# A change to a kernel

A Trainium2 kernel in raw Bass. Each change is traced through the code before it is run; then its result is given, and at the end why.

## The inputs

From the reference program:

~~~python
D_MODEL = 1024
BATCH = 1
SEQ = 256
DEPTH = 2
GRID_W = 64
CTX_LEN = 256
MIX_HALF = D_MODEL // 2
RET_HEADS = 4
RET_DV = MIX_HALF // RET_HEADS
RET_DK = RET_DV // 2
RET_DECAY_BASE = 5
GLA_HEADS = 4
GLA_DV = MIX_HALF // GLA_HEADS
GLA_DK = GLA_DV // 2
GLA_GATE_RANK = 16
GLA_GATE_TAU = 16.0
SCAN_CHUNK = 64
RET_QK = RET_HEADS * RET_DK
RET_V = RET_HEADS * RET_DV
GLA_QK = GLA_HEADS * GLA_DK
GLA_V = GLA_HEADS * GLA_DV
EVEN_SPLITS = (RET_QK, RET_QK, RET_V, RET_V, GLA_QK, GLA_QK, GLA_V, GLA_V, 2 * GLA_GATE_RANK)
EVEN_PROJ = 2 * RET_QK + 2 * RET_V + 2 * GLA_QK + 2 * GLA_V + 2 * GLA_GATE_RANK
ATT_HEAD_DIM = 64
ATT_Q_HEADS = D_MODEL // ATT_HEAD_DIM
ATT_GROUP = 4
ATT_KV_HEADS = ATT_Q_HEADS // ATT_GROUP
WINDOW = 128
ATT_BLOCK = 128
ATT_QW = ATT_Q_HEADS * ATT_HEAD_DIM
ATT_KVW = ATT_KV_HEADS * ATT_HEAD_DIM
ATT_PROJ = ATT_QW + 2 * ATT_KVW
ROPE_BASE = 10000.0
D_FF = 4 * D_MODEL
DEEPNORM_ALPHA = (2.0 * DEPTH) ** 0.25
LN_EPS = 1e-5
RMS_EPS = 1e-6
def setup_inputs(seed=0):
    out = dict(first_inputs(seed))
    for name, value in second_inputs(seed + 1).items():
        if name != "x":
            out[name + "_2"] = value
    return out
def setup_inputs(seed=0):
    import zlib
    import numpy as np
    out = dict(_drawn_inputs(seed))
    spreads = {}
    factors = {'ev_gla_gk_b': 8.0,
     'ev_gla_norm_g': 8.0,
     'od_sink': 8.0,
     'norm1_g_2': 4.004,
     'norm2_g_2': 7.382,
     'lb_logits_2': 7.178,
     'rec_out_g_2': 8.0,
     'q_norm_g_2': 8.0,
     'k_norm_g_2': 8.0,
     'idx_k_norm_g_2': 6.263,
     'idx_k_norm_b_2': 7.14,
     'attn_out_g_2': 8.0,
     'b_rg_2': 8.0,
     'b_re_2': 28.753}
    for name, (base, spread) in spreads.items():
        noise = np.random.default_rng([zlib.crc32(name.encode()), seed]).standard_normal(out[name].shape)
        drawn = base * np.exp(spread * noise) if base else spread * noise
        out[name] = __import__('jax').numpy.asarray(drawn.astype(out[name].dtype))
    for name, factor in factors.items():
        out[name] = (out[name] * factor).astype(out[name].dtype)
    return out
~~~

## The kernel

This version passes the check below. Parts that the changes do not touch are left out, as marked.

~~~python
from contextlib import ExitStack
import numpy as np
import concourse.bass as bass
from concourse import mybir
ALU = mybir.AluOpType
ACT = mybir.ActivationFunctionType
AX = mybir.AxisListType
F32 = mybir.dt.float32
I32 = mybir.dt.int32
P = 128
D = 1024
KC = D // P
T = 256
# ... lines 14 to 19 left out
RING = 4
# ... lines 21 to 110 left out
UP_ROWS = {(1, "s4"): 2, (2, "11"): 3, (3, "11"): 4, (3, "s4"): 5, (4, "s1"): 6, (5, "11"): 7, (6, "11"): 8,
           (7, "11"): 9, (7, "s4"): 10}
UP_PRODUCTS = ("11", "12", "s1", "s2", "s4", "s3", "22")
# ... lines 114 to 123 left out
PRODUCTS = ("11", "12", "s4", "s1", "s2", "s3", "22")
def vectors(l):
    return 2 if l < 2 else 1
def slot_of(i):
    return (i + 3) % RING
# ... lines 129 to 139 left out
def weight_stream():
# ... lines 141 to 147 left out
    up0 = [("up0", 0), ("mod1", 2), ("mod1", 3), ("up0", 1)]
    for c in range(2, 7):
        up0 += [("mod1", c + 2), ("up0", c)]
    up0 += [("mod1", 9), ("mod1", 10), ("up0", 7), ("mod1", 11)]
    return ([("mod0", c) for c in MOD_FIRST] + with_mods("ev_in", 7) + part("mod1", 0, 2) + part("out0", 0, 2)
            + up0 + part("down0", 0, 16) + [("od_qkv", c) for c in (2, 0, 1)]
            + part("out1", 0, 2) + with_mods("up1", 8) + part("down1", 0, 8)
            + [("w_in", c) for c in W_IN_ORDER] + part("out2", 0, 2))
def build(nc, I, out):
    STREAM = weight_stream()
    load_no = {key: n for n, key in enumerate(STREAM)}
# ... lines 159 to 165 left out
    with ExitStack() as ctx:
        def sb(name, shape, dt=F32):
            return ctx.enter_context(nc.sbuf_tensor(name, shape, dt))
        def sem(name):
            return ctx.enter_context(nc.semaphore(name))
        psum = ctx.enter_context(nc.psum_tensor("psum", [P, BANKS, 512], F32))
        wring = sb("wring", [P, RING, KC, 512])
# ... lines 173 to 176 left out
        lnb = sb("lnb", [P, 2, D])
# ... lines 178 to 215 left out
        up_t1, up_t2 = (region(lnb[:, :, :].rearrange("p a b -> p (a b)"), 1024 * a, 4, T) for a in range(2))
# ... lines 217 to 367 left out
        w13_ring = [wring[:, 2 * a:2 * a + 2, :, :] for a in range(2)]
# ... lines 369 to 386 left out
        w_landed = [sem(f"w_landed{s}") for s in range(RING)]
# ... lines 388 to 431 left out
        x_ready = sem("x_ready")
        roped = sem("roped")
        lg_full = sem("lg_full")
        negm_ready = sem("negm_ready")
        sink_ready = sem("sink_ready")
        e_ready = sem("e_ready")
        eT_full = sem("eT_full")
        eT_by_act = sem("eT_by_act")
        eT_by_dve = sem("eT_by_dve")
        rden_ready = sem("rden_ready")
        rates_full = sem("rates_full")
        rates_kept = sem("rates_kept")
        o_full = sem("o_full")
        y_made = sem("y_made")
        xn_ready = sem("xn_ready")
        lf_ready = sem("lf_ready")
        aqk_ready = sem("aqk_ready")
        ik_ready = sem("ik_ready")
        diff_ready = sem("diff_ready")
        edec_ready = sem("edec_ready")
        ql_ready = sem("ql_ready")
        kl_ready = sem("kl_ready")
        neg2_ready = sem("neg2_ready")
        e2_ready = sem("e2_ready")
        mix_ready = sem("mix_ready")
        final_ready = sem("final_ready")
        amat_zero = sem("amat_zero")
        kln_ready = sem("kln_ready")
        rfs_ready = sem("rfs_ready")
        sexp_ready = sem("sexp_ready")
        sc_ready = sem("sc_ready")
        lbd_ready = sem("lbd_ready")
        lbs_ready = sem("lbs_ready")
        sg_ready = sem("sg_ready")
        ind_ready = sem("ind_ready")
        slots_ready = sem("slots_ready")
        table_ready = sem("table_ready")
        blank_ready = sem("blank_ready")
        blank_out = sem("blank_out")
        x_spread = sem("x_spread")
        xs_in = [sem(f"xs_in{a}") for a in range(2)]
        xs_turned = sem("xs_turned")
        hs_ready = sem("hs_ready")
        w13_in = [sem(f"w13_in{a}") for a in range(3)]
        w2_in = [sem(f"w2_in{a}") for a in range(3)]
        up_done = sem("up_done")
        he_ready = sem("he_ready")
        he_turned = sem("he_turned")
        heT_ready = sem("heT_ready")
        down_done = sem("down_done")
        asum_ready = sem("asum_ready")
        wt_ready = sem("wt_ready")
        wt1_used = sem("wt1_used")
        wt2_used = sem("wt2_used")
        wt4_used = sem("wt4_used")
# ... lines 487 to 492 stand in the diff
        h_ready = sem("h_ready")
        ysb_ready = sem("ysb_ready")
        y_stored = [sem(f"y_stored{a}") for a in range(3)]
        pick_ready = sem("pick_ready")
        pick_turned = sem("pick_turned")
        late_ready = sem("late_ready")
        first_ready = sem("first_ready")
        late_added = sem("late_added")
        yg_in = [sem(f"yg_in{t}") for t in range(2)]
        route_ready = sem("route_ready")
        route_exp = sem("route_exp")
        rates = []
        slot_free = {}
        def att_bank(n):
            return psum[:, ATT_BANKS[n], :]
        def att_pair(j):
            return psum[:, ATT_BANKS[2 * j]:ATT_BANKS[2 * j] + 2, :]
        ROWS_DMAS = 9
        L2_DMAS = 8
        bank_no = {}
        full_no = {}
        def full(name):
            return full_no[name] + 1
        def step_no(l, p, s):
            return FIRST_STEP[l] + DOWN_STEPS * p + s
        def step_place(n):
            l = 1 if n >= FIRST_STEP[1] else 0
            return l, (n - FIRST_STEP[l]) // DOWN_STEPS, (n - FIRST_STEP[l]) % DOWN_STEPS
        def product_of(name, n):
            return product_full, len(PRODUCTS) * (n // DOWN_STEPS) + PRODUCTS.index(name) + 1
        def used(name, n):
            if n % DOWN_STEPS == DOWN_STEPS - 1:
                return product_of(name, n)
            sem_of = {"s1": wt1_used, "s2": wt2_used, "22": wt4_used}[name]
            return sem_of, (DOWN_STEPS - 1) * (n // DOWN_STEPS) + n % DOWN_STEPS + 1
        def tile_columns(l, t):
            return slice((t - (X0 if l else 0)) * P, (t - (X0 if l else 0) + 1) * P)
        def hidden(l, s, half):
            at = 8 * (s // 2) + 2 * (s % 2) + 4 * half
            return slice(at, at + 2)
        def hidden_ready(l, s):
# ... lines 534 to 539 stand in the diff
        def rows_of_half(s, half):
            at = 2 * (s % 2) + 4 * half
            return slice(at, at + 2)
        def down_key(l, p, s, cols):
            return f"down{l}", 8 * p + 2 * (s // 2) + cols
        def bank(name):
            return psum[:, bank_no[name] % BANKS, :]
        def freed(name):
            return bank_freed[bank_no[name] % BANKS]
        def moved(name):
            return freed(name), bank_no[name] // BANKS + 1
        def bank_of(name, n):
            return bank(name).rearrange("p (a n) -> p a n", a=n)
        PARTS = {"mlp0c": (0, 1, 1, 0, 2, 2), "mlp0x": (0, 1, 0, T, 2, 2), "mix1c": (1, 0, 1, 0, 2, 3), "mix1x": (1, 0, 0, T, 2, 3),
                 "mlp1a": (1, 1, 0, 0, 1, 3), "mlp1b": (1, 1, 0, P, 1, 3), "mix2a": (2, 0, 0, 0, 1, 4), "mix2b": (2, 0, 0, P, 1, 4),
                 "moea": (2, 1, 0, 0, 1, 4), "moeb": (2, 1, 0, P, 1, 4)}
        def shift_of(part, k):
            l, half, v = PARTS[part][:3]
            return modp[:, 0, k:k + 1] if (l, half) == (2, 1) else modc[:, l, 24 * half + k, v:v + 1]
        def scale_of(part, k):
            l, half, v = PARTS[part][:3]
            return modp[:, 1, k:k + 1] if (l, half) == (2, 1) else modc[:, l, 24 * half + 8 + k, v:v + 1]
        def banks_of(part):
            return range(KC if part == "mix0" else KC * PARTS[part][4] // 4)
        LEADS = {"0c": (0, T, 2), "0x": (T, 2 * T, 2), "1a": (0, P, 4), "1b": (P, 2 * P, 4)}
        block = ctx.enter_context(nc.Block())
        @block.tensor
        def _(pe):
            count, fulls = [0], [0]
            def claim(name, summed=False):
                i = count[0]
                count[0] += 1
                assert name not in bank_no
                bank_no[name] = i
                if not summed:
                    full_no[name] = fulls[0]
                    fulls[0] += 1
                if i >= BANKS:
                    pe.wait_ge(bank_freed[i % BANKS], i // BANKS)
                return psum[:, i % BANKS, :]
            def weights(key):
                i = load_no[key]
                pe.wait_ge(w_landed[slot_of(i)], 16 * (i // RING + 1))
                return wring[:, slot_of(i), :, :]
            def mm(o, a, b, first=True, last=True):
                return nc.tensor.matmul(o, a, b, start=first, stop=last)
            def turn(o, a):
                n = a.shape[0]
                return nc.tensor.transpose(o, a, ident[0:n, 0:n])
            def mod_rows():
                pe.wait_ge(vec32_ready, 1)
                for i, c in enumerate(MOD_FIRST):
                    w = weights(("mod0", c))
# ... lines 593 to 608 left out
            def sum_rows(chunk):
# ... lines 610 to 614 left out
                slot_free[load_no[(f"mod{l}", m)]] = [(mod_summed, done)]
# ... lines 616 to 639 left out
            def release(key):
                slot_free[load_no[key]] = [(bank_full, fulls[0])]
# ... lines 642 to 660 left out
                    last = mm(o[:, 0:hi - lo], w[:, k, f * P:(f + 1) * P], hT[:, k, lo:hi], k == 0, k == KC - 1)
                last.then_inc(bank_full, 1)
            def tokens(name, w, t, width=512, at=0, chunk=None):
                sum_rows(chunk)
                o = claim(name)
                for k in range(KC):
                    last = mm(o[:, 0:width], hT[:, k, t * P:(t + 1) * P], w[:, k, at:at + width], k == 0, k == KC - 1)
                last.then_inc(bank_full, 1)
            def out_project(l, y, tiles, between=None):
                for t in tiles:
                    n = t if l == 0 else t - X0
                    if l != 1:
                        pe.wait_ge(*moved(f"yT{l}{n}0"))
                        pe.wait_ge(*moved(f"yT{l}{n}1"))
                    for c in range(2):
                        if c == 1 and between is not None:
                            between()
                        w = weights((f"out{l}", c))
                        o = claim(f"out{l}{c}{t}")
                        for k in range(KC):
                            last = mm(o, y[:, k, n * P:(n + 1) * P], w[:, k, :], k == 0, k == KC - 1)
                        last.then_inc(bank_full, 1)
                        if t == NT - 1:
                            release((f"out{l}", c))
            def turn_y(l, src, t, n):
                for b in range(2):
                    o = claim(f"yT{l}{t}{b}")
                    for j in range(4):
                        k = 4 * b + j
                        last = turn(o[:, j * P:(j + 1) * P], src[:, n, k * P:(k + 1) * P])
                    last.then_inc(bank_full, 1)
            def lead(part):
                lo, hi, per = LEADS[part]
                w = weights((f"up{part[0]}", 0))
                for b in range(4 // per):
                    o = claim(f"up{part}{b}")
                    for j in range(per):
                        f = b * per + j
                        for k in range(KC):
                            last = mm(o[:, j * (hi - lo):(j + 1) * (hi - lo)], w[:, k, f * P:(f + 1) * P], hT[:, k, lo:hi],
                                      k == 0, k == KC - 1)
                    last.then_inc(bank_full, 1)
            def up_slot(c):
                w = weights(("up0", c))
                low, high = w[:, 0:4, :], w[:, 4:8, :]
                weight = {"11": low[:, :, 0:T], "12": high[:, :, 0:T], "s1": up_t1, "s2": up_t2, "s4": high[:, :, T:2 * T],
                          "s3": low[:, :, T:2 * T], "22": high[:, :, 0:T]}
                token = {"11": hT[:, 0:4, 0:T], "12": hT[:, 4:8, 0:T], "s1": up_s[0], "s2": up_s[1], "s4": up_s[3],
                         "s3": up_s[2], "22": hT[:, 4:8, T:2 * T]}
                banks = {}
                for name in UP_PRODUCTS:
                    if (c, name) in UP_ROWS:
# ... lines 713 to 732 stand in the diff
                        banks[at] = claim(f"up0{c}{at}", True)
                    for j in range(2):
                        for k in range(4):
                            last = nc.tensor.matmul(banks[at][:, j * T:(j + 1) * T], weight[name][:, k, j * P:(j + 1) * P],
                                                    token[name][:, k, :], start=new and j == 0 and k == 0,
                                                    stop=j == 1 and k == 3, skip_group_check=True)
                    last.then_inc(up_full, 1)
                slot_free[load_no[("up0", c)]] = [up_product("22", c)]
            def up_project(l, n):
                release((f"up{l}", 0))
                for c in range(1, 8):
                    w = weights((f"up{l}", c))
                    for f in range(4):
                        features(f"up{l}{4 * c + f}", w, f, 0, n, due(f"up{l}", c, f))
                    release((f"up{l}", c))
            def down_step(l, p, s, outs, names):
                n = step_no(l, p, s)
                a, b = (tile_columns(l, t) for t in DOWN_PAIRS[l][p])
                w0, w1 = (wring[:, slot_of(load_no[down_key(l, p, s, c)]), :, :] for c in range(2))
                h, sums = h1s[l], asum[:, n % 2]
                for name in names:
                    if s == 0:
                        outs[name] = claim(f"down{l}{p}{name}", True)
                    if name == "11":
                        if s % 2 == 0:
                            weights(down_key(l, p, s, 0))
                        if p == 0:
                            pe.wait_ge(*hidden_ready(l, s))
                        left, right = h[:, hidden(l, s, 0), a], w0[:, rows_of_half(s, 0), :]
                    elif name == "12":
                        left, right = h[:, hidden(l, s, 1), a], w0[:, rows_of_half(s, 1), :]
                    elif name == "s4":
                        if s % 2 == 0:
                            weights(down_key(l, p, s, 1))
                        pe.wait_ge(asum_ready, n + 1)
                        left, right = sums[:, 2], w1[:, rows_of_half(s, 1), :]
                    elif name == "s1":
                        pe.wait_ge(wt_ready, 4 * n + 1)
                        left, right = sums[:, 0], wt1[l]
                    elif name == "s2":
                        pe.wait_ge(wt_ready, 4 * n + 3)
                        left, right = sums[:, 1], wt2[l]
                    elif name == "s3":
                        pe.wait_ge(wt_ready, 4 * n + 2)
                        left, right = h[:, hidden(l, s, 0), b], w1[:, rows_of_half(s, 0), :]
                    else:
                        pe.wait_ge(wt_ready, 4 * n + 4)
                        left, right = h[:, hidden(l, s, 1), b], wt4[l][s % len(wt4[l])]
                    for j in range(2):
                        last = mm(outs[name], left[:, j, :], right[:, j, :], s == 0 and j == 0, s == DOWN_STEPS - 1 and j == 1)
                    if s == DOWN_STEPS - 1:
                        last.then_inc(product_full, 1)
                    elif name == "s1":
# ... lines 786 to 790 left out
                if s % 2 == 1:
                    slot_free[load_no[down_key(l, p, s, 0)]] = [used("s2", n), (wt_ready, 4 * n + 4)]
                    slot_free[load_no[down_key(l, p, s, 1)]] = [used("22", n)]
# ... lines 794 to 921 left out
            pe.wait_ge(x_ready, 2)
# ... lines 923 to 927 left out
            pe.wait_ge(x_ready, 4)
# ... lines 929 to 933 left out
            release(("up0", 0))
# ... lines 935 to 945 left out
            pe.wait_ge(x_ready, 6)
# ... lines 947 to 979 left out
            pe.wait_ge(x_ready, 8)
# ... lines 981 to 1054 left out
            def turn_first():
                pe.wait_ge(x_ready, 9)
# ... lines 1057 to 1060 left out
            pe.wait_ge(x_ready, 10)
# ... lines 1062 to 1334 left out
        def _(sp):
# ... lines 1336 to 1358 left out
            for i, key in enumerate(STREAM):
                if i >= RING:
                    for wait in slot_free[i - RING]:
                        sp.wait_ge(*wait)
                src = source(key)
                sp.dma_start(wring[:, slot_of(i), :, 0:src.shape[1]],
                             src.rearrange("(k p) n -> p k n", p=P)).then_inc(w_landed[slot_of(i)], 16)
            def by_halves(w):
                return w.rearrange("p (h c) n -> p h c n", h=2)
            def load_up(e):
                if e < 2:
                    for w in range(2):
                        for wait in slot_free[len(STREAM) + 2 * e + w - RING]:
# ... lines 1372 to 1397 left out
                        sp.dma_start(w13_spill[:, w, k:k + 4],
                                     src[0, bass.ds(e, 1)].rearrange("a (p k) n -> p (a k) n", p=P)[:, k:k + 4],
                                     cond=needed).then_inc(w13_in[2], 16)
            def load_spill_down(n):
                e, needed = spill_expert(n)
                if n > 0:
                    sp.wait_ge(down_done, AT[NEXP + n - 1] + 1)
                sp.dma_start(by_halves(w2_spill), I["w2_2"][0, bass.ds(e, 1)].rearrange("a (h p c) n -> p (a h) c n", h=2, c=2),
                             cond=needed).then_inc(w2_in[2], 16)
            load_up(0)
            load_down(0)
            load_up(1)
            load_down(1)
            load_spill_up(0)
            load_spill_down(0)
            for k in range(SPILLS):
                load_up(2 * k + 2)
                if 0 < k:
                    load_spill_down(k)
                load_up(2 * k + 3)
                load_down(2 * k + 2)
                if k + 1 < SPILLS:
                    load_spill_up(k + 1)
                load_down(2 * k + 3)
        @block.gpsimd
        def _(pool):
            steps = [0]
            def step(ins):
                steps[0] += 1
                ins.then_inc(pool_step, 1)
                pool.wait_ge(pool_step, steps[0])
            step(nc.gpsimd.memset(gkw[0:33, :], 0.0))
            nc.gpsimd.memset(lrT[32:33, :], 1.0).then_inc(gkw_ready, 1)
            pool.dma_start(gkw[0:16, 0:256], I["ev_gla_gk_w"][0, 0]).then_inc(mix0_in, 16)
            pool.dma_start(gkw[16:32, 256:512], I["ev_gla_gk_w"][0, 1]).then_inc(mix0_in, 16)
            pool.dma_start(gkw[32:33, :], I["ev_gla_gk_b"].rearrange("a b c -> a (b c)")).then_inc(mix0_in, 16)
            pool.dma_start(normg, I["ev_gla_norm_g"].to_broadcast([P, P])).then_inc(mix0_in, 16)
            pool.dma_start(theta, I["ev_ret_theta"].rearrange("a b c -> a (b c)").to_broadcast([P, 8])).then_inc(mix0_in, 16)
            pool.dma_start(sinkb, I["od_sink"].to_broadcast([P, 16])).then_inc(sink_in, 16)
            pool.wait_ge(gkw_ready, 1)
            step(nc.gpsimd.memset(half_neg, -0.5))
            roots = [0]
            def inverse_roots(aps):
                for a in aps:
                    roots[0] += 1
                    pool.wait_ge(rate_ready, roots[0])
                    nc.gpsimd.tensor_tensor(a, a, half_neg[:, 0:a.shape[1]], ALU.pow).then_inc(rate_done, 1)
            def norm_vectors(n, s, v):
                pool.wait_ge(s, v)
                l, j = n // 2, n % 2
                pool.dma_start(lnb[:, 0, :], I["ln_g"][l, j:j + 1, :].to_broadcast([P, D])).then_inc(ln_in, 16)
                pool.dma_start(lnb[:, 1, :], I["ln_b"][l, j:j + 1, :].to_broadcast([P, D])).then_inc(ln_in, 16)
# ... lines 1450 to 1455 stand in the diff
            pool.wait_ge(blank_ready, 1)
            pool.dma_start(x_slots.rearrange("(g p) n -> p g n", p=P),
                           tmp[:, 0:D].unsqueeze(1).to_broadcast([P, GROUPS, D])).then_inc(blank_out, 16)
            pool.dma_start(y_slots[(NEXP - LATE) * SLOTS:NEXP * SLOTS, :], tmp[:, 0:D]).then_inc(blank_out, 16)
            norm_vectors(2, x_ready, 8)
            pool.dma_start(rope.rearrange("p a b -> p (a b)"), I["const_rope"]).then_inc(rope_in, 16)
            inverse_roots([lnr] * 2)
            for at, vec in ((0, "idx_k_norm_g_2"), (HD, "idx_k_norm_b_2")):
                pool.dma_start(ikn[:, at:at + HD], I[vec].to_broadcast([P, HD])).then_inc(ikn_in, 16)
            norm_vectors(3, x_ready, 10)
            def column(vec):
                return I[vec].rearrange("a d -> d a")
            inverse_roots([lnr] * 2)
            inverse_roots([lnr] * 2)
            pool.wait_ge(x_ready, 12)
            for dst, src in ((relb[0:NBUCKET, :], I["rel_bias_2"]), (hot[0:NBUCKET, :], I["const_buckets"])):
                pool.dma_start(dst, src).then_inc(rel_loaded, 16)
            for dst, src in (
                (gcol[0:HD, 0:1], column("q_norm_g_2")), (gcol[HD:P, 0:1], column("q_norm_g_2")),
                (gcol[0:HD, 1:2], column("k_norm_g_2")), (gcol[HD:P, 1:2], column("k_norm_g_2")),
                (wr[:, :, 0:4], I["w_rg_2"][0].rearrange("(p k) n -> p k n", p=P)),
                (wr[:, :, 4:20], I["w_re_2"][0].rearrange("(p k) n -> p k n", p=P)),
                (brr[:, 0:4], I["b_rg_2"].to_broadcast([P, 4])), (brr[:, 4:20], I["b_re_2"].to_broadcast([P, NEXP])),
            ):
                pool.dma_start(dst, src).then_inc(l2_in, 16)
            for part in ("mix2a", "mix2b"):
                for b in banks_of(part):
                    pool.wait_ge(*moved(f"xT{part}{b}"))
            pool.dma_start(levels, I["const_levels"]).then_inc(lev_in, 16)
            inverse_roots([lnr] * 2)
            nc.gpsimd.memset(amat, 0.0).then_inc(amat_zero, 1)
            pool.wait_ge(*moved("rel"))
            pool.dma_start(rel_scratch, relE[0:8, 0:2 * T - 1]).then_inc(rel_out, 16)
            pool.wait_ge(rel_out, 16)
            def bias_tile(i):
                pool.dma_start(biasT[i], bass.AP(tensor=rel_scratch.tensor, offset=P,
                                                 ap=[[1, P], [2 * T - 1, 8], [1, KEYS[i]]])).then_inc(rel_in[i], 16)
            bias_tile(0)
            pool.dma_start(rowg[:, 0, :], I["rec_out_g_2"].to_broadcast([P, 512])).then_inc(rowg_in, 16)
            pool.dma_start(rowg[:, 1, :], I["attn_out_g_2"].to_broadcast([P, 512])).then_inc(rowg_in, 16)
            pool.wait_ge(modc_ready, 4)
            for j in range(2):
                pool.dma_start(modp_scratch[j].rearrange("(k p) -> p k", p=P), modc[:, 2, 24 + 8 * j:32 + 8 * j, 0],
                               allow_slow_non_contiguous=True).then_inc(modp_out, 16)
            pool.wait_ge(modp_out, 32)
            pool.dma_start(modp[:, :, :], modp_scratch.rearrange("j (p k) -> p j k", p=P)).then_inc(modp_in, 16)
            pool.wait_ge(kln_ready, 1)
            def decayed_keys(n):
                pool.wait_ge(edec_ready, n + 1)
                if n > 1:
                    pool.wait_ge(bank_full, full(f"lev{n - 2}1"))
                kl, rk, ed = keys_half(n, kls[n % 2]), keys_half(n, rkT), keys_half(n, edecs[n % 2])
# ... lines 1508 to 1549 left out
        def _(act):
# ... lines 1551 to 1556 left out
            def signal(ins, s):
                counts[s.name] = counts.get(s.name, 0) + 1
                ins.then_inc(s, 1)
                act.wait_ge(s, counts[s.name])
# ... lines 1561 to 1623 left out
            def up_result(c):
                act.wait_ge(*moved(f"up0{c}c"))
                act.wait_ge(*moved(f"up0{c}d"))
                first, second = h1s[0][:, 4 * c:4 * c + 2, :], h1s[0][:, 4 * c + 2:4 * c + 4, :]
                step(f(first, first, ACT.Relu))
                act.wait_ge(*moved(f"up0{c}b"))
# ... lines 1630 to 1633 left out
            def up_partial(c, name, at, dst):
                act.wait_ge(*up_product(name, c))
                return f(dst, bank_of(f"up0{c}{at}", 2), ACT.Copy)
            def up_partials(c):
                c11, c12, c21, c22 = up_places(c)
                signal(up_partial(c, "11", "a", c11), up_kept)
                signal(up_partial(c, "s1", "b", c22), up_kept)
# ... lines 1641 to 1643 left out
                free(up_partial(c, "s3", "a", c21), f"up0{c}a")
# ... lines 1645 to 1728 left out
            def keep_products(l, p):
                n = step_no(l, p, DOWN_STEPS - 1)
                for name, dst in (("11", p11), ("s1", ps1[l])):
# ... lines 1732 to 1893 left out
        def _(dve):
# ... lines 1895 to 1901 left out
            def signal(ins, s):
                counts[s.name] = counts.get(s.name, 0) + 1
                ins.then_inc(s, 1)
                dve.wait_ge(s, counts[s.name])
# ... lines 1906 to 1918 left out
            def sum_part(chunk, k0, k1):
# ... lines 1920 to 1922 left out
                i = load_no[(f"mod{l}", m)]
                if k0 == 0:
                    dve.wait_ge(w_landed[slot_of(i)], 16 * (i // RING + 1))
                    if n >= 2:
                        dve.wait_ge(bank_full, full("mod%d_%d" % SUMMED[n - 2]))
                for k in range(k0, k1):
                    for v in range(V):
                        acc, w = modsum(n, v), wring[:, slot_of(i), k, :]
# ... lines 1931 to 2021 left out
                        dve.wait_ge(*moved(f"gate{l}{0 if prefix.startswith('out') else 1}{half_no}{v}"))
                    ready(name)
                    free(v_.tensor_tensor(ubuf, bank(name), gate[:, gv, cs], ALU.mult), name)
                    dve.wait_ge(*moved(name))
                    step(v_.scalar_tensor_tensor(xres[:, t, cs], xres[:, t, cs], alpha, ubuf, ALU.mult, ALU.add))
            def residual_norm(l, prefix, t):
                for half in range(2):
                    residual(l, f"{prefix}{l}", half, (t,))
                layer_norm(2 * l, (t,))
            def layer_norm(n, tiles):
                dve.wait_ge(ln_in, 32 * (n + 1))
                for t in tiles:
                    x = xres[:, t, :]
                    for c in range(2):
                        step(v_.bn_stats(lnstat[:, c, :], x[:, c * 512:(c + 1) * 512]))
                    step(v_.bn_aggr(lnagg, lnstat.rearrange("p a b -> p (a b)")))
                    v_.tensor_scalar(lnr, lnagg[:, 1:2], LN_EPS, None, ALU.add).then_inc(rate_ready, 1)
                    rates.append(lnr)
                    step(v_.scalar_tensor_tensor(x, x, lnagg[:, 0:1], lnb[:, 0, :], ALU.subtract, ALU.mult))
                    dve.wait_ge(rate_done, len(rates))
                    signal(v_.scalar_tensor_tensor(x, x, lnr, lnb[:, 1, :], ALU.mult, ALU.add), x_ready)
                    tiles_done[0] += 1
                    dve.wait_ge(x_ready, tiles_done[0])
            tiles_done = [0]
            def head_rate(src, heads, out_rate, scratch, width, eps=RMS_EPS):
                step(v_.tensor_tensor(scratch, src, src, ALU.mult))
                step(v_.tensor_reduce(out_rate, scratch.rearrange("p (h d) -> p h d", h=heads), AX.X, ALU.add))
                root(v_.tensor_scalar(out_rate, out_rate, 1.0 / width, eps, ALU.mult, ALU.add), out_rate)
            def rms_row(t, dealt=False):
                x = xres[:, X0 + t, :]
                step(v_.tensor_tensor_reduce(out=xn[:, t, :], in0=x, in1=x, scale=1.0, scalar=0.0, op0=ALU.mult,
                                             op1=ALU.add, accum_out=lnr))
                root(v_.tensor_scalar(lnr, lnr, 1.0 / D, RMS_EPS, ALU.mult, ALU.add), lnr)
                dst = xn[:, t, :]
                if dealt:
                    dst, x = dst.rearrange("p (k q) -> p k q", k=KC), x.rearrange("p (q k) -> p k q", k=KC)
                signal(v_.tensor_scalar(dst, x, lnr, None, ALU.mult), xn_ready)
            def mods_beside(l):
                for i in range(4, 32):
                    if due(f"up{l}", i // 4, i % 4) is not None:
                        add_row(due(f"up{l}", i // 4, i % 4))
                    if i % 2 == 1:
                        sum_mods(f"up{l}", i // 4, i % 4 // 2)
            def up_token_sums():
                for part in ("mlp0c", "mlp0x"):
                    for b in banks_of(part):
                        dve.wait_ge(*moved(f"xT{part}{b}"))
                a11, a12 = hT[:, 0:4, 0:T], hT[:, 4:8, 0:T]
                a21, a22 = hT[:, 0:4, T:2 * T], hT[:, 4:8, T:2 * T]
                signal(v_.tensor_tensor(up_s[0], a22, a21, ALU.subtract), us_ready)
                signal(v_.scalar_tensor_tensor(up_s[1], a11, -1.0, up_s[0], ALU.mult, ALU.subtract), us_ready)
                signal(v_.scalar_tensor_tensor(up_s[3], up_s[1], -1.0, a12, ALU.mult, ALU.subtract), us_ready)
            def up_token_sum_3():
# ... lines 2075 to 2093 stand in the diff
            def up_weight_sum_4(c):
                b11, b12, b21, b22 = up_weights(c)
                dve.wait_ge(*up_product("12", c))
                signal(v_.tensor_tensor(b21, up_t2, b21, ALU.add), ut_ready)
            def up_add(c, at, name, dst):
                dve.wait_ge(*up_product(name, c))
                free(v_.tensor_tensor(dst, dst, bank_of(f"up0{c}{at}", 2), ALU.add), f"up0{c}{at}")
            def up_sums(c):
                c11, c12, c21, c22 = up_places(c)
                pieces = UP_HALVES[c]
                sum_half(*pieces[0])
# ... lines 2105 to 2112 stand in the diff
                dve.wait_ge(up_kept, 3 * (c - 1) + 3)
                up_add(c, "b", "s4", c12)
                for name in UP_PRODUCTS:
                    if (c, name) in UP_ROWS:
                        add_row((1, UP_ROWS[c, name]))
                for piece in pieces[2:]:
                    sum_half(*piece)
                dve.wait_ge(*moved(f"up0{c}a"))
                signal(v_.tensor_tensor(c22, c22, c21, ALU.add), up_added)
                up_add(c, "d", "22", c21)
            def token_sums(n):
                l, p, s = step_place(n)
                a, b = (tile_columns(l, t) for t in DOWN_PAIRS[l][p])
                h, sums = h1s[l], asum[:, n % 2]
                a11, a12 = h[:, hidden(l, s, 0), a], h[:, hidden(l, s, 1), a]
                a21, a22 = h[:, hidden(l, s, 0), b], h[:, hidden(l, s, 1), b]
                if p == 0:
                    dve.wait_ge(*hidden_ready(l, s))
                if n - 2 >= FIRST_STEP[l]:
                    dve.wait_ge(*used("s2", n - 2))
                step(v_.tensor_tensor(sums[:, 0], a22, a21, ALU.subtract))
                step(v_.scalar_tensor_tensor(sums[:, 1], a11, -1.0, sums[:, 0], ALU.mult, ALU.subtract))
                v_.tensor_tensor(a21, a11, a21, ALU.subtract)
                signal(v_.scalar_tensor_tensor(sums[:, 2], sums[:, 1], -1.0, a12, ALU.mult, ALU.subtract), asum_ready)
            def down_halves(n):
                l, p, s = step_place(n)
                return [wring[:, slot_of(load_no[down_key(l, p, s, c)]), :, :] for c in range(2)]
            def weight_sums_begin(n):
                l, p, s = step_place(n)
                if s % 2 == 0:
                    for c in range(2):
                        i = load_no[down_key(l, p, s, c)]
                        dve.wait_ge(w_landed[slot_of(i)], 16 * (i // RING + 1))
                w0, w1 = down_halves(n)
                top, low = rows_of_half(s, 0), rows_of_half(s, 1)
                if n > FIRST_STEP[l]:
                    dve.wait_ge(*used("s1", n - 1))
                signal(v_.tensor_tensor(wt1[l], w0[:, top, :], w1[:, top, :], ALU.add), wt_ready)
                signal(v_.tensor_tensor(w1[:, top, :], w1[:, top, :], w1[:, low, :], ALU.add), wt_ready)
            def weight_sum_2(n):
                l, p, s = step_place(n)
                w0, w1 = down_halves(n)
                if n > FIRST_STEP[l]:
                    dve.wait_ge(*used("s2", n - 1))
                signal(v_.tensor_tensor(wt2[l], wt1[l], w1[:, rows_of_half(s, 1), :], ALU.add), wt_ready)
            def weight_sum_4(n):
                l, p, s = step_place(n)
                w0, w1 = down_halves(n)
                if n - len(wt4[l]) >= FIRST_STEP[l]:
                    dve.wait_ge(*used("22", n - len(wt4[l])))
                signal(v_.tensor_tensor(wt4[l][s % len(wt4[l])], wt2[l], w0[:, rows_of_half(s, 1), :], ALU.add), wt_ready)
            def sums_of_step(n, more=True):
                weight_sums_begin(n)
# ... lines 2166 to 2186 left out
            def first_right_begin(l, p):
                dve.wait_ge(*moved(f"down{l}{p}s1"))
# ... lines 2189 to 2301 left out
            keep_v(4, 2)
            add_row((0, 8))
            keep_v(4, 3)
            sum_mods("ev_in", 5, 0)
            states(0)
            add_row((0, 9))
            states(1)
            sum_mods("ev_in", 6, 0)
            states(2)
            add_row((0, 10))
            states(3)
            add_row((0, 11))
            def keep(name, dst, mask, n=4):
                ready(name)
                free(v_.copy_predicated(dst, mask.bitcast(I32).unsqueeze(1).to_broadcast([P, n, P]),
                                   bank_of(name, n)), name)
            def backward_scores(t):
                for half in range(2):
                    dve.wait_ge(*moved(f"sc{t}{half}0"))
                    keep(f"sc{t}{half}1", amask[t % 2][:, 4 * half:4 * half + 4, :], cst("win1"))
            def gains(t):
                dve.wait_ge(*moved(f"vg05{t}"))
                g3 = gtok[:, t, 512:D].rearrange("p (h d) -> p h d", h=4)
                step(v_.tensor_tensor(g3, g3, normg.unsqueeze(1).to_broadcast([P, 4, P]), ALU.mult))
            for t in range(3):
                gains(t)
            backward_scores(0)
            gains(3)
            finish_mod(0, 4, 12)
            for t in range(NT):
                if t + 1 < NT:
                    backward_scores(t + 1)
                dve.wait_ge(sq_ready, t + 1)
                rate = hsum[:, t % 2, :]
                root(v_.tensor_scalar(rate, rate, 1.0 / P, RMS_EPS, ALU.mult, ALU.add), rate)
                for half in range(2):
                    o = ready(f"o{t}{half}")
                    for hp in range(4):
                        gs = gtok[:, t, (2 * hp + half) * P:(2 * hp + half + 1) * P]
                        last = v_.scalar_tensor_tensor(gs, o[:, hp * P:(hp + 1) * P], rate[:, 4 * half + hp:4 * half + hp + 1],
                                                       gs, ALU.mult, ALU.mult)
                    free(last, f"o{t}{half}")
                    dve.sem_inc(y_ready, 1)
            sum_half(0, 0)
            for t in range(NT - 1):
                residual(0, "out0", 0, (t,))
                sum_half((t + 1) // 2, (t + 1) % 2)
                residual(0, "out0", 1, (t,))
                layer_norm(0, (t,))
            modulate("mlp0c")
            add_row((1, 0))
            residual_norm(0, "out", NT - 1)
            modulate("mlp0x")
# ... lines 2355 to 2361 stand in the diff
            for c in range(1, 8):
                up_sums(c)
            add_row((1, 11))
            token_sums(0)
            for n in range(2):
                sums_of_step(n)
            finish_mod(1, 0, 12)
            for n in range(2, DOWN_STEPS):
                sums_of_step(n)
            n = DOWN_STEPS
            first_left(0, 0)
            weight_sums_begin(n)
            first_right_begin(0, 0)
            first_right(0, 0)
            weight_sum_2(n)
            second_right(0, 0)
            second_left(0, 0)
            weight_sum_4(n)
            second_left_end(0, 0)
            token_sums(n + 1)
            sums_of_step(n + 1)
            layer_norm(1, (2,))
            sums_of_step(n + 2)
            layer_norm(1, (3,))
            for n in range(DOWN_STEPS + 3, 2 * DOWN_STEPS):
                sums_of_step(n, n < 2 * DOWN_STEPS - 1)
            first_left(0, 1)
            first_right_begin(0, 1)
            first_right(0, 1)
            modulate("mix1x")
            second_right(0, 1)
            second_left(0, 1)
            second_left_end(0, 1)
            layer_norm(1, (0, 1))
            def keep_values(t):
                move(f"v1{t}", v1[:, t, :], bank(f"v1{t}")[:, 0:T])
            for t in range(2, NT):
                keep_values(t)
            modulate("mix1c")
            dve.wait_ge(rope_in, 16)
            cos = rope[:, 0:1, :].to_broadcast([P, 2, T])
            sin = rope[:, 1:2, :].to_broadcast([P, 2, T])
            for name in ("rotk", "rot00", "rot01", "rot10", "rot11"):
                b = int(name[3:], 2) if name != "rotk" else None
                src, dst = (k_raw, kT[:, :, T:2 * T]) if b is None else (q_raw[:, 2 * b:2 * b + 2, :], qT[:, 2 * b:2 * b + 2, :])
                ready(name)
                rt3 = rope_t.rearrange("p (a n) -> p a n", a=2)
                free(v_.tensor_tensor(rt3, bank_of(name, 2), sin, ALU.mult), name)
                for n in ("k1x",) if b is None else (f"q1{b // 2}{b % 2}",):
                    dve.wait_ge(*moved(n))
                step(v_.tensor_tensor(src, src, cos, ALU.mult))
                dve.wait_ge(*moved(name))
# ... lines 2414 to 2820 left out
~~~

## The check

Each version is built for the chip and then run in the instruction-level simulator with its race detector on. The run must end, and the outputs must be finite and agree with the reference within bounds. A version can fail by a data race, a semaphore race, a deadlock, NaN or inf, wrong values, a read of memory that it has not written, or a refusal by the build. The simulator fills memory that was never written with NaN and refuses most reads of bytes that still belong to an earlier tile.

## Change 1, to the kernel above

~~~diff
--- before.py
+++ after.py
@@ -487,6 +487,7 @@
         product_full = sem("product_full")
         us_ready = sem("us_ready")
         ut_ready = sem("ut_ready")
+        ut_by_pool = sem("ut_by_pool")
         up_full = sem("up_full")
         up_kept = sem("up_kept")
         up_added = sem("up_added")
@@ -534,6 +535,9 @@
             return h_ready, 2 * (s // 2) + 5 if l == 0 else 8 * (s // 2) + 17
         def up_product(name, c):
             return up_full, len(UP_PRODUCTS) * (c - 1) + UP_PRODUCTS.index(name) + 1
+        def up_weights(c):
+            w = wring[:, slot_of(load_no[("up0", c)]), :, :]
+            return w[:, 0:4, 0:T], w[:, 0:4, T:2 * T], w[:, 4:8, 0:T], w[:, 4:8, T:2 * T]
         def up_places(c):
             h = h1s[0][:, 4 * c:4 * c + 4, :]
             return h[:, 0:2, 0:T], h[:, 2:4, 0:T], h[:, 0:2, T:2 * T], h[:, 2:4, T:2 * T]
@@ -713,20 +717,20 @@
                         sum_rows((1, UP_ROWS[c, name]))
                     if name == "s1":
                         pe.wait_ge(us_ready, 1)
-                        pe.wait_ge(ut_ready, 4 * (c - 1) + 1)
+                        pe.wait_ge(ut_by_pool, 2 * (c - 1) + 1)
                     elif name == "s2":
                         pe.wait_ge(us_ready, 2)
-                        pe.wait_ge(ut_ready, 4 * (c - 1) + 3)
+                        pe.wait_ge(ut_ready, 2 * (c - 1) + 1)
                         pe.wait_ge(up_kept, 3 * (c - 1) + 1)
                     elif name == "s4":
                         pe.wait_ge(us_ready, 3)
                         pe.wait_ge(up_kept, 3 * (c - 1) + 2)
                     elif name == "s3":
                         pe.wait_ge(us_ready, 4)
-                        pe.wait_ge(ut_ready, 4 * (c - 1) + 2)
+                        pe.wait_ge(ut_by_pool, 2 * (c - 1) + 2)
                         pe.wait_ge(up_kept, 3 * (c - 1) + 3)
                     elif name == "22":
-                        pe.wait_ge(ut_ready, 4 * (c - 1) + 4)
+                        pe.wait_ge(ut_ready, 2 * (c - 1) + 2)
                     at = {"11": "a", "12": "c", "s1": "b", "s2": "a", "s4": "b", "s3": "a", "22": "d"}[name]
                     new = at not in banks
                     if new:
@@ -1450,6 +1454,17 @@
             norm_vectors(0, carried_ready, 6)
             inverse_roots([hsum[:, t % 2, :] for t in range(NT)])
             inverse_roots([lnr] * 4)
+            pool.wait_ge(x_ready, 4)
+            for c in range(1, 8):
+                b11, b12, b21, b22 = up_weights(c)
+                i = load_no[("up0", c)]
+                pool.wait_ge(w_landed[slot_of(i)], 16 * (i // RING + 1))
+                if c > 1:
+                    pool.wait_ge(*up_product("s1", c - 1))
+                    pool.wait_ge(ut_ready, 2 * (c - 2) + 1)
+                nc.gpsimd.tensor_tensor(up_t1, b11, b12, ALU.add).then_inc(ut_by_pool, 1)
+                pool.wait_ge(ut_by_pool, 2 * (c - 1) + 1)
+                nc.gpsimd.tensor_tensor(b12, b12, b22, ALU.add).then_inc(ut_by_pool, 1)
             norm_vectors(1, asum_ready, 1)
             inverse_roots([lnr] * 4)
             nc.gpsimd.memset(tmp[:, 0:D], 0.0).then_inc(blank_ready, 1)
@@ -2075,19 +2090,9 @@
                 for b in range(2):
                     dve.wait_ge(bank_full, full(f"up0x{b}"))
                 signal(v_.tensor_tensor(up_s[2], hT[:, 0:4, 0:T], up_s[2], ALU.subtract), us_ready)
-            def up_weights(c):
-                w = wring[:, slot_of(load_no[("up0", c)]), :, :]
-                return w[:, 0:4, 0:T], w[:, 0:4, T:2 * T], w[:, 4:8, 0:T], w[:, 4:8, T:2 * T]
-            def up_weight_sums(c):
-                b11, b12, b21, b22 = up_weights(c)
-                i = load_no[("up0", c)]
-                dve.wait_ge(w_landed[slot_of(i)], 16 * (i // RING + 1))
-                if c > 1:
-                    dve.wait_ge(*up_product("s1", c - 1))
-                signal(v_.tensor_tensor(up_t1, b11, b12, ALU.add), ut_ready)
-                signal(v_.tensor_tensor(b12, b12, b22, ALU.add), ut_ready)
             def up_weight_sum_2(c):
                 b11, b12, b21, b22 = up_weights(c)
+                dve.wait_ge(ut_by_pool, 2 * (c - 1) + 1)
                 if c > 1:
                     dve.wait_ge(*up_product("s2", c - 1))
                 signal(v_.tensor_tensor(up_t2, up_t1, b22, ALU.add), ut_ready)
@@ -2105,8 +2110,6 @@
                 dve.wait_ge(up_kept, 3 * (c - 1) + 1)
                 up_add(c, "c", "12", c11)
                 up_weight_sum_4(c)
-                if c < 7:
-                    up_weight_sums(c + 1)
                 sum_half(*pieces[1])
                 if c < 7:
                     up_weight_sum_2(c + 1)
@@ -2355,7 +2358,6 @@
             add_row((1, 1))
             sum_half(2, 0)
             up_token_sums()
-            up_weight_sums(1)
             up_weight_sum_2(1)
             sum_half(2, 1)
             up_token_sum_3()
~~~

### Trace

1. The diff, in order.
 - Hunk 1 adds semaphore `ut_by_pool`.
 - Hunk 2 moves `up_weights` to build scope. It gives four quarter views of a `wring` slot.
 - Hunk 3 changes the PE waits: s1 and s3 wait on `ut_by_pool` at 2(c-1)+1 and 2(c-1)+2. s2 and 22 wait on `ut_ready` at 2(c-1)+1 and 2(c-1)+2.
 - Hunk 4 adds a gpsimd loop for c = 1..7. It writes `up_t1` and `b12`, waiting on `x_ready`, `w_landed`, `up_full`, `ut_ready` and its own `ut_by_pool`.
 - Hunk 5 removes `up_weight_sums` from DVE and adds a `ut_by_pool` wait to `up_weight_sum_2`.
 - Hunks 6 and 7 remove the two calls of `up_weight_sums`.

2. Names and operands. `up_weights` uses `wring`, `slot_of`, `load_no` and `T`, all defined before the block. Both printed calls of the removed function are gone. Each new gpsimd operand is SBUF F32: `up_t1` is a [P,4,T] region of `lnb`, and the others are [P,4,256] views of a slot. No PSUM operand is present, which matters because the Trainium skill's GPSIMD page says that engine cannot touch PSUM. Both inputs of each add span all partitions, and each core serves its own sixteen. The add is F32, like the removed one.

3. Count of `ut_ready`. DVE now issues sum_2(1), giving 1. Then `up_sums(c)` issues sum_4(c) and, for c < 7, sum_2(c+1).
 - c=1: sum_4(1)=2, sum_2(2)=3.
 - c=4: sum_4(4)=8, sum_2(5)=9.
 - c=7: sum_4(7)=14.
 PE s2 at c=4 waits 7, which is sum_2(4). PE 22 at c=4 waits 8, and at c=7 it waits 14. All match. `signal` counts by semaphore name, so its self-wait follows the new totals.

4. Count of `ut_by_pool`. Pool gives 2(c-1)+1 for `up_t1` and 2(c-1)+2 for `b12`. At c=1 these are 1 and 2, at c=4 they are 7 and 8, at c=7 they are 13 and 14. PE s1 waits 1, 7, 13 and s3 waits 2, 8, 14. s1 reads `up_t1`, and s3 reads `low[:, :, T:2 * T]`, which is `b12`. These match.

5. Can two Pool increments come out of order? Between `b12` of c-1 and `up_t1` of c there is no self-wait on the even value. The GPSIMD page says a core starts N+1 only once its share of N is done, and an instruction completes when all eight cores are done. Completion of N+1 therefore implies completion of N, and the increments rise in order. Only Pool increments this semaphore, so an odd count cannot be met by a wrong increment.

6. Pool against itself. The first add reads `b12`; the second overwrites it after `pool.wait_ge(ut_by_pool, 2 * (c - 1) + 1)`. The second add of c-1 and the first add of c share nothing writable: one uses the slot of c-1, the other uses the slot of c and `up_t1`. Closed.

7. Overwriting `up_t1` at c > 1. Its readers are PE s1(c-1) and DVE sum_2(c-1). Pool waits `up_product("s1", c - 1)`: for c=2 that is `up_full` 3, for c=5 it is 24, for c=7 it is 38. With seven products per c and s1 third, each is the right increment. It also waits `ut_ready` at 2(c-2)+1: 1 for c=2, 7 for c=5, 11 for c=7. By step 3 these are sum_2(1), sum_2(4) and sum_2(6). Both readers are covered.

8. First write of `up_t1` at c=1. It lies in `lnb`, which `norm_vectors(0, ...)` fills and `layer_norm(0, ...)` reads. The old writer ran on DVE, behind those reads. Pool now waits `x_ready` 4. Tiles 0 to 2 give 1 to 3, and `residual_norm(0, "out", NT - 1)` gives 4. That increment sits on the last instruction, the one reading `lnb[:, 1, :]`; the read of `lnb[:, 0, :]` is stepped before it. DVE also waited `ln_in` first, so the load has landed. Pool may start during `modulate("mlp0x")`, earlier than before. Nothing printed there reads `lnb`; the definition of `modulate` is left out.

9. Reload of `lnb`. `norm_vectors(1, asum_ready, 1)` follows the loop. `asum_ready` 1 comes from `token_sums(0)`, after `up_sums(7)`. That function ends with `up_add(c, "d", "22", c21)`, which waits product 22 of c=7, and PE issues s1(7) and s2(7) ahead of it. PE matmuls complete in program order by the tensor page. No reader of `up_t1` or `up_t2` remains.

10. Slot accesses. Pool waits `w_landed[slot_of(i)]` at 16*(i // RING + 1), as DVE did. Quarter by quarter: PE "11" reads b11, "12" reads b21, "s4" reads b22, "s3" reads b12 after the sum. Pool writes only b12, and no raw PE read of b12 exists in `up_slot`. DVE sum_2 reads b22 while Pool may read it too, which is harmless. DVE sum_4 writes b21 after product 12, and Pool does not touch b21.
 DVE lost its direct `w_landed` wait for b22. It now waits `ut_by_pool` at 2(c-1)+1, and that increment comes after Pool's `w_landed` wait, so the landing is ordered through Pool. Sum_4(c) follows sum_2(c) on the same engine.

11. Refill of the slot. SP waits `up_product("22", c)`. PE reached 22 only after s3 waited for Pool's second add, and after `ut_ready` 2(c-1)+2 for sum_4. So Pool's reads of b22 and write of b12 both precede the reload. This holds at c=7 too.

12. Is there a wait cycle? Before the loop Pool needs only the roots of `hsum` and four `lnr`, all raised before `x_ready` 4. In the loop at c+1 it needs s1(c), sum_2(c) and the landed slot.
 - s1(c) needs `ut_by_pool` 2(c-1)+1 from the previous trip, plus token sums.
 - sum_2(c) was issued in `up_sums(c-1)`, or before the loop for c=1.
 - DVE waits for Pool's trip c+1 at sum_2(c+1), after `sum_half(*pieces[1])`. The removed DVE code waited for the same s1(c) and the same landing before that piece, so the new point is later and asks nothing more.
 - At c=1, sum_2(1) follows `up_token_sums`; Pool trip 1 needs nothing from DVE beyond `x_ready` 4.
 Pool work behind the loop starts at `asum_ready`, which also comes after all `up_sums`. There is no cycle.

13. Orders lost with the removed block. DVE no longer waits s1(c) in `up_sums(c)` before `pieces[1]`. The overwrite of `up_t2` in sum_2(c+1) still has `dve.wait_ge(*up_product("s2", c - 1))` in its own numbering, and s2 comes after s1. The copy of s1 out of its bank is ACT's, under its own wait. Nothing printed leans on the removed wait.

14. Engine port. DVE and Pool may block each other on the shared SBUF pair. The SBUF page describes a lock held for one instruction, so this costs time only.

15. Weighing. No fault was found. The riskiest new access is Pool's rewrite of `up_t1` on another engine while DVE and PE read it. It is closed by `pool.wait_ge(*up_product("s1", c - 1))` with `pool.wait_ge(ut_ready, 2 * (c - 2) + 1)`. The remaining doubt is unseen use of `lnb` or `ut_ready` in the left-out parts. The forecast is a pass.

Verdict before the run: it passes the check (chance of passing: 90 in 100).

### Result

The version passed the check. It also gave the right result on a Trainium2 chip.

## Why change 1 passed

A near version failed with a data race:

~~~text
RaceCondition: Single-core race (core 0)
WRITE(lnb) without proper synchronization with prior op READ(lnb) which is DVE instruction #394, but this WRITE is only synchronized with DVE instructions through #393.
Prior Instruction I-8465 : DVE TensorTensor wait:S[up_full]>=4 out=[dt.float32@lnb_set+1024:[[2048, 128], [1, 1024]]] in=[dt.float32@lnb_set:[[2048, 128], [1, 1024]], dt.float32@wring_set+14592:[[16384, 128], [512, 4], [1, 256]]] op=AluOpType.add  update:S[ut_ready]++1
[cut]
~~~

From that version to this one:

~~~diff
--- before.py
+++ after.py
@@ -1462,4 +1462,5 @@
                 if c > 1:
                     pool.wait_ge(*up_product("s1", c - 1))
+                    pool.wait_ge(ut_ready, 2 * (c - 2) + 1)
                 nc.gpsimd.tensor_tensor(up_t1, b11, b12, ALU.add).then_inc(ut_by_pool, 1)
                 pool.wait_ge(ut_by_pool, 2 * (c - 1) + 1)
~~~

`up_t1` is one buffer with a writer on Pool and readers on two engines. Before trip c rewrites it, both readers of trip c-1 must be done. `pool.wait_ge(*up_product("s1", c - 1))` covers the matmul. `pool.wait_ge(ut_ready, 2 * (c - 2) + 1)` covers `up_weight_sum_2(c - 1)`, the (2(c-2)+1)-th increment of `ut_ready`.

The near version lacks only that second line. Its message names a DVE add that reads `lnb_set`, writes `lnb_set+1024`, waits `up_full` >= 4 and raises `ut_ready`. Product s2 of c=1 is number 4, so this is `up_weight_sum_2(2)`, increment 3. The unordered write is likely Pool's `up_t1` at c=3, where the added line waits for exactly 3. There the s1 wait (`up_full` 10) covers the matmul but not this DVE read, because PE waits for `ut_ready` 3 only at s2 of c=2, after s1. The refill of the slot for c=3 waits for product 22 of c=1, which waits for `ut_ready` 2, one increment short. SP's earlier waits in the same queue, on sums of `mod1` chunks, can reach further into DVE, but the message shows that the order ended at DVE #393, one instruction before this read. At c=2 a slot refill likely gave the order by way of `sum_half(2, 1)`; the body of that helper is left out.

The deciding rule comes from code and message: a rewrite must be ordered after every reader, and the completion of a reader on one engine does not stand in for a reader on another engine that the first engine had not yet waited for. The Trainium skill's overview states that engines synchronize only through semaphores.

The trace in hindsight. The forecast was right. Step 7 decided it: it named both readers of `up_t1` and matched 1, 7 and 11 to `up_weight_sum_2` of c = 1, 4 and 6; these recount correctly, as do 3, 24 and 38 of `up_full`.

Step 12 is false where it says "Before the loop Pool needs only the roots": `norm_vectors(0, carried_ready, 6)` also waits `carried_ready` 6 there. That wait does not close a cycle, since `layer_norm(0, ...)` needs the loads behind it through `ln_in` before `x_ready` can reach 4.

Steps 8 and 15 left unseen uses of `lnb` (such as `modulate`) and of `ut_ready` open; the passing run settles them for the simulator, and the chip gave the right result.

To carry over. When a buffer's writer moves to another engine, list every reader of the previous trip, including those on the old writer's own engine, where the self-wait in `signal` used to suffice. Match each to a wait with the exact count.
